# Two-layer conditioned transformer with latent attention, pooling, Fourier mixing and MLPs

A Trainium2 kernel in Tile, and a series of changes to it. Each change is traced through the code, then its result is given.

The kernel runs a two-layer diffusion transformer on 256 tokens of width 2048, with layer 0 mixing tokens by latent attention plus pooling and layer 1 by a Fourier transform. Weights stream from DRAM through six `W` slots, ScalarE and VectorE split most of them into high and low `F32R` parts, and TensorE accumulates the products in eight PSUM banks. Activations live in 36 shared slots of `ap`, and the residual stream `x` stays in SBUF throughout. Most modulation vectors are computed on VectorE, with their weight rows fetched by `load` at the rate set in `pace` and completed vectors recorded in `whole`. `manual_schedule` keeps SP and PE in written order; the tile framework supplies the slots and the semaphores.

## The inputs

The reference program's inputs, by name, type and shape:

~~~text
x: float32 [1, 256, 2048]
c: float32 [1, 2048]
ctx: float32 [1, 256, 2048]
c_ctx: float32 [2048]
w_mod: float32 [2, 2048, 12288]
b_mod: float32 [2, 12288]
norm1: float32 [2, 2048]
norm2: float32 [2, 2048]
w_in: float32 [1, 2048, 1856]
q_norm: float32 [1, 512]
w_uq: float32 [1, 512, 1536]
kv_norm: float32 [1, 256]
w_ukv: float32 [1, 256, 2048]
w_pool: float32 [1, 4, 256, 256]
pool_scale: float32 [1, 1024]
w_out_even: float32 [1, 2048, 2048]
w_out_odd: float32 [1, 2048, 2048]
w_mlp1: float32 [2, 2048, 8192]
w_mlp2: float32 [2, 8192, 2048]
final_norm: float32 [2048]
~~~

## The kernel

This version passes the check below.

~~~python
import math
from contextlib import ExitStack
import numpy as np
import concourse.bass as bass
import concourse.tile as tile
from concourse import mybir
from concourse._compat import with_exitstack
F32 = mybir.dt.float32
F32R = mybir.dt.float32r
AF = mybir.ActivationFunctionType
ALU = mybir.AluOpType
AX = mybir.AxisListType
P = 128
T = 256
D = 2048
NB = D // P
DFF = 8192
NH = 8
NP = NH // 2
QR = 512
KVR = 256
EPS = 1e-6
FIRST = T / math.sqrt(T * 512)
SCALE = 192 ** -0.5
WINDOWS = (2, 4, 8, 16)
LATE = 2
V_N1 = (0, 16)
V_N2 = (32, 48)
V_FN = 64
V_QN = 80
V_KN = 84
V_PS = 86
V_BM = (94, 190)
V_END = 286
@with_exitstack
def hybrid_dit(ctx: ExitStack, tc: tile.TileContext, xT, ctxT, c2, cb_in, vecs, wmod_s, wmod0, wmod1,
               w_kq, w_pl, w_uq, w_ukv, w_pool, w_oe, w_oo, w1, w2,
               rope, band, ident_in, sel_in, dftc, dftn, out):
    nc = tc.nc
    ctx.enter_context(tc.manual_schedule(engines={mybir.EngineType.SP, mybir.EngineType.PE}))
    cp = ctx.enter_context(tc.tile_pool(name="cp", bufs=1))
    wp = ctx.enter_context(tc.tile_pool(name="wp", bufs=6))
    hp = ctx.enter_context(tc.tile_pool(name="hp", bufs=6))
    ap = ctx.enter_context(tc.tile_pool(name="ap", bufs=36))
    sp = ctx.enter_context(tc.tile_pool(name="sp", bufs=8))
    sq = ctx.enter_context(tc.tile_pool(name="sq", bufs=2))
    tp = ctx.enter_context(tc.tile_pool(name="tp", bufs=4))
    pp = ctx.enter_context(tc.tile_pool(name="pp", bufs=8, space=bass.MemoryType.PSUM))
    def unit(name="u"):
        return ap.tile([P, 512], F32R, name=name, tag="a")
    def funit(name="fu"):
        return ap.tile([P, 512], F32, name=name, tag="a")
    def scr(name="s"):
        return sp.tile([P, T], F32, name=name, tag="s")
    def stat(name):
        return sq.tile([P, T], F32, name=name, tag="st")
    def bank(name="mm"):
        return pp.tile([P, 512], F32, name=name, tag="mm")
    def tiny(n, name="t"):
        return tp.tile([P, 16], F32, name=name, tag=name)[:, :n]
    def half(b, i):
        return b[:, i * T:(i + 1) * T]
    def mm(o, l, r, start, stop):
        nc.tensor.matmul(o, l, r, start=start, stop=stop, skip_group_check=True)
    todo, late = [], []
    pace = [0.0, 0.0]
    whole = set()
    def mod_vector(l, which, norm=None):
        src = wmod0[which - 2] if l == 0 else wmod1[which]
        for j in range(NB):
            todo.append((l, which, norm, j, src[j]))
    def mod_step():
        l, which, norm, j, src = todo.pop(0)
        w = wp.tile([P, 2048], F32, name="W", tag="W")
        nc.sync.dma_start(w, src)
        late.append((w, l, which, norm, j))
    def mod_sums():
        while late:
            w, l, which, norm, j = late.pop(0)
            nc.vector.scalar_tensor_tensor(w, w, 1.0, cb, ALU.mult, ALU.mult,
                                           accum_out=mods[l][:, which, j:j + 1])
            if j == NB - 1:
                whole.add((l, which))
                v = mods[l][:, which]
                b = V_BM[l] + which * NB
                nc.vector.tensor_tensor(v, v, vec[:, b:b + NB], ALU.add)
                if norm is not None:
                    scales(mods[l], which, norm)
    def mod_rest():
        while todo:
            mod_step()
            mod_sums()
        mod_sums()
        pace[1] = 0.0
    def load(src, n=2048):
        mod_sums()
        w = wp.tile([P, 2048], F32, name="W", tag="W")
        nc.sync.dma_start(w[:, :n], src)
        pace[1] += pace[0]
        while pace[1] >= 1 and todo:
            pace[1] -= 1
            mod_step()
        return w
    def split(w, lo, n, nn):
        h = hp.tile([P, 1024], F32R, name="H", tag="H")
        l = hp.tile([P, 1024], F32R, name="L", tag="L")
        nc.scalar.copy(h[:, :n], w[:, lo:lo + n])
        nc.vector.tensor_tensor(l[:, :n], w[:, lo:lo + n], h.bitcast(F32)[:, :n], ALU.subtract)
        return [(h[:, i:i + nn], l[:, i:i + nn]) for i in range(0, n, nn)]
    def split_act(u, src, n=T):
        nc.scalar.copy(u[:, :n], src)
        nc.vector.tensor_tensor(u[:, n:2 * n], src, u.bitcast(F32)[:, :n], ALU.subtract)
    def split_pair(h, l, src):
        nc.scalar.copy(h, src)
        nc.vector.tensor_tensor(l, src, h.bitcast(F32), ALU.subtract)
    def wide(ps, wts, j, acts, first, last):
        js = slice(j * P, (j + 1) * P)
        n = len(wts)
        for k, (h, l) in enumerate(wts):
            mm(ps, h[:, js], acts[k], first and k == 0, False)
            mm(ps[:, T:], l[:, js], acts[k][:, :T], False, last and k == n - 1)
    def narrow(o, wts, j, acts, first, last):
        js = slice(j * P, (j + 1) * P)
        n = len(wts)
        for k, (h, l) in enumerate(wts):
            mm(o, h[:, js], acts[k][:, :T], first and k == 0, False)
            mm(o, h[:, js], acts[k][:, T:], False, False)
            mm(o, l[:, js], acts[k][:, :T], False, last and k == n - 1)
    def plain(o, wts, j, acts, first, last):
        js = slice(j * P, (j + 1) * P)
        n = len(wts)
        for k, w in enumerate(wts):
            mm(o, w[:, js], acts[k], first and k == 0, last and k == n - 1)
    def linear(tiles, acts, evac, nb=4, slim=False, drain=False):
        if slim:
            banks = [bank() for _ in range(nb // 2)]
            ps = [half(banks[j // 2], j % 2) for j in range(nb)]
        else:
            ps = [bank() for _ in range(nb)]
        for i, (srcs, k0) in enumerate(tiles):
            for s, src in enumerate(srcs):
                w = load(src)
                final = i == len(tiles) - 1
                for k in (0, 2):
                    wts = split(w, k * 512, 1024, 512)
                    first, last = i == 0 and k == 0, final and k == 2
                    part = acts[k0 + k:k0 + k + 2]
                    if drain and final:
                        if k == 0:
                            held = wts
                            yield
                            continue
                        wts, part = held + wts, acts[k0:k0 + 4]
                    for j in range(4):
                        o = ps[4 * s + j]
                        if slim:
                            narrow(o, wts, j, part, first and j % 2 == 0, last and j % 2 == 1)
                        else:
                            wide(o, wts, j, part, first, last)
                        if last and not slim:
                            evac(4 * s + j, o)
                        elif last and j % 2:
                            evac(4 * s + j - 1, ps[4 * s + j - 1])
                            evac(4 * s + j, o)
                    yield
    def run(steps):
        for _ in steps:
            pass
    def weave(main, filler):
        for n in main:
            for _ in range(n):
                next(filler, None)
        run(filler)
    def sumsq(acc, src, first):
        if first:
            nc.scalar.square(acc, src)
        else:
            q = scr("q")
            nc.scalar.square(q, src)
            nc.vector.tensor_tensor(acc, acc, q, ALU.add)
    def token_sums(ps, src, n, first, last, nb=2):
        for b in range(nb):
            mm(ps[:, b:b + 1], src[:, b * P:(b + 1) * P], ones[n], first and b == 0, last and b == nb - 1)
    def rstd(ps, nb=2, first=False):
        v, s, r, a = (tiny(4, m)[:, :nb] for m in ("va", "sd", "rr", "nw"))
        if first:
            nc.scalar.activation(s, ps[:, :nb], AF.Sqrt, bias=eps)
        nc.vector.tensor_scalar(v, ps[:, :nb], EPS, None, ALU.add)
        if not first:
            nc.scalar.activation(s, v, AF.Sqrt)
        nc.vector.reciprocal(r, s)
        nc.vector.tensor_tensor(a, r, r, ALU.mult)
        nc.vector.scalar_tensor_tensor(a, a, -0.5, v, ALU.mult, ALU.mult)
        nc.vector.scalar_tensor_tensor(r, a, 1.5, r, ALU.add, ALU.mult)
        return r
    def rstd_of(parts):
        ps = bank("var")
        for i, a in enumerate(parts):
            token_sums(ps, a, D, i == 0, i == len(parts) - 1)
        return rstd(ps, 2, len(parts) > 1)
    def spread(r, nb=2):
        o = bank("rb")
        for b in range(nb):
            d = scr("dg")[:, :P]
            nc.vector.tensor_scalar(d, ident, r[:, b:b + 1], None, ALU.mult)
            mm(o[:, b * P:(b + 1) * P], one, d, True, True)
        return o[:, :nb * P]
    def modulated(src, r, scol, bcol):
        u = unit("h")
        t = scr("xr")
        nc.vector.scalar_tensor_tensor(t, src, scol, r, ALU.mult, ALU.mult)
        nc.scalar.activation(u[:, :T], t, AF.Identity, bias=bcol)
        nc.vector.scalar_tensor_tensor(u[:, T:], t, bcol, u.bitcast(F32)[:, :T], ALU.add, ALU.subtract)
        return u
    def scales(m, which, norm, lo=0, n=NB):
        v = m[:, which, lo:lo + n]
        nc.vector.scalar_tensor_tensor(v, v, 1.0, vec[:, norm + lo:norm + lo + n], ALU.add, ALU.mult)
    def renorm(acc, l, wsc, wsh):
        assert (l, wsc) in whole and (l, wsh) in whole
        r = spread(rstd_of(acc))
        return [modulated(x[:, i], r, mods[l][:, wsc, i:i + 1], mods[l][:, wsh, i:i + 1]) for i in range(NB)]
    c2s = cp.tile([P, 32], F32, name="c2s")
    nc.sync.dma_start(c2s, c2)
    one = cp.tile([P, P], F32, name="one")
    nc.gpsimd.memset(one, 1.0)
    own = cp.tile([P, 2], F32, name="own")
    nc.gpsimd.memset(own, 0.0)
    nc.gpsimd.memset(own[:64, 0:1], 1.0)
    nc.gpsimd.memset(own[64:, 1:2], 1.0)
    eps = cp.tile([P, 1], F32, name="eps")
    nc.gpsimd.memset(eps, EPS)
    ones = {}
    for n in (D, QR, KVR):
        ones[n] = cp.tile([P, 1], F32, name=f"ones{n}")
        nc.gpsimd.memset(ones[n], 1.0 / n)
    vec = cp.tile([P, V_END], F32, name="vec")
    ident = cp.tile([P, P], F32, name="ident")
    sel = cp.tile([P, 2], F32, name="sel")
    cb = cp.tile([P, D], F32, name="cb")
    x = cp.tile([P, NB, T], F32, name="x")
    mods = [cp.tile([P, 6, NB], F32, name=f"mods{l}") for l in range(2)]
    cmod = cp.tile([P, 2, NB], F32, name="cmod")
    def column(i):
        return vec[:, i:i + 1]
    csil = cp.tile([P, 2, NB], F32, name="csil")
    nc.scalar.activation(csil.rearrange("p a b -> p (a b)"), c2s, AF.Silu)
    cstf = funit("cstf").rearrange("p (k s) -> p k s", s=32)
    nc.gpsimd.memset(cstf, 0.0)
    nc.vector.tensor_copy(cstf[:, :, 0], csil[:, 0])
    nc.vector.tensor_copy(cstf[:, :, 1], csil[:, 1])
    def start_tile(row, g, which, kh):
        w = load(wmod_s[which * 8 + g, kh])
        o = half(row, 1 - which)
        for kb in range(8):
            j = 32 * (kb % 4)
            mm(o[j:j + 32], cstf[:, 8 * kh + kb, :], w[:, kb * T:(kb + 1) * T],
               which == 1 and kh == 0 and kb < 4, which == 0 and kh == 1 and kb > 3)
    def start_columns(row, g):
        rs = funit("rows")
        nc.scalar.copy(rs, row)
        tr = bank("mtr")
        for which in (1, 0):
            for j in range(2):
                i = 2 * which + j
                lo = (1 - which) * T + j * P
                mm(tr[:, 2 * i:2 * i + 2], rs[:, lo:lo + P], sel, True, True)
        trv = tr[:, :8].rearrange("p (w j s) -> p w j s", w=2, s=2)
        b = vec[:, V_BM[0]:V_BM[0] + 2 * NB].rearrange("p (w n) -> p w n", n=NB)[:, :, 2 * g:2 * g + 2]
        for m, s in ((cmod, 1), (mods[0], 0)):
            nc.vector.tensor_tensor(m[:, 0:2, 2 * g:2 * g + 2], trv[:, :, :, s], b, ALU.add)
            scales(m, 1, V_N1[0], 2 * g, 2)
    qa = [bank(f"qa{i}") for i in range(2)]
    ka = [bank(f"ka{i}") for i in range(3)]
    pu0 = [bank(f"pu{tb}") for tb in range(2)]
    hx, hc, cx = [], [], []
    def by_token(us, k, h, l):
        for tb in range(2):
            ts, tl = slice(tb * P, (tb + 1) * P), slice(T + tb * P, T + (tb + 1) * P)
            mm(us[tb], hx[k][:, ts], h, k == 0, False)
            mm(us[tb], hx[k][:, ts], l, False, False)
            mm(us[tb], hx[k][:, tl], h, False, k == NB - 1)
    def latents(g, wkq, wpl):
        for k in (2 * g, 2 * g + 1):
            hc.append(modulated(cx[k // 2][:, k % 2], rc, cmod[:, 1, k:k + 1], cmod[:, 0, k:k + 1]))
            hx.append(modulated(x[:, k], rx, mods[0][:, 1, k:k + 1], mods[0][:, 0, k:k + 1]))
        kv = split(wkq, 0, 768, 384)
        wq = split(wkq, 768, 1024, 512)
        pl = split(wpl, 1024 * (g % 2), 1024, 512)
        for n in range(2):
            k = 2 * g + n
            h, l = kv[n]
            for j in range(3):
                js = slice(j * P, (j + 1) * P)
                for s, u in enumerate((hc[k], hx[k])):
                    o = half(ka[j], s)
                    mm(o, h[:, js], u[:, :T], k == 0 and s == 0, False)
                    mm(o, h[:, js], u[:, T:], False, False)
                    mm(o, l[:, js], u[:, :T], False, k == NB - 1 and s == 1)
            for j in range(4):
                narrow(half(qa[j // 2], j % 2), wq[n:n + 1], j, hx[k:k + 1], k == 0 and j % 2 == 0,
                       k == NB - 1 and j % 2 == 1)
            yield
            by_token(pu0, k, *pl[n])
            yield
    accs = [stat("accx"), stat("accc")]
    wide_ = hp.tile([P, 1024], F32, name="sqx", tag="L")
    for i in range(0, NB, 4):
        v = x[:, i:i + 4]
        nc.sync.dma_start(v, xT[:, i:i + 4])
        v = v.rearrange("p a b -> p (a b)")
        if i == 0:
            nc.scalar.square(wide_, v)
        else:
            q = hp.tile([P, 1024], F32, name="sq", tag="H")
            nc.scalar.square(q, v)
            nc.vector.tensor_tensor(wide_, wide_, q, ALU.add)
    nc.vector.tensor_tensor(wide_[:, :512], wide_[:, :512], wide_[:, 512:], ALU.add)
    nc.vector.tensor_tensor(accs[0], wide_[:, :T], wide_[:, T:2 * T], ALU.add)
    wide_ = hp.tile([P, 512], F32, name="sqc", tag="L")
    for i in range(0, NB, 2):
        cx.append(funit("cx").rearrange("p (a b) -> p a b", b=T))
        nc.sync.dma_start(cx[-1], ctxT[:, i:i + 2])
        v = cx[-1].rearrange("p a b -> p (a b)")
        if i == 0:
            nc.scalar.square(wide_, v)
        else:
            q = hp.tile([P, 512], F32, name="sq", tag="H")
            nc.scalar.square(q, v)
            nc.vector.tensor_tensor(wide_, wide_, q, ALU.add)
    nc.vector.tensor_tensor(accs[1], wide_[:, :T], wide_[:, T:2 * T], ALU.add)
    nc.sync.dma_start(vec, vecs)
    nc.sync.dma_start(sel, sel_in)
    nc.sync.dma_start(ident, ident_in)
    norms = [rstd_of([a]) for a in accs]
    rxc = funit("rxc")
    rx, rc = half(rxc, 0), half(rxc, 1)
    nc.scalar.copy(rx, spread(norms[0]))
    nc.scalar.copy(rc, spread(norms[1]))
    lat = iter(())
    for g in range(8):
        row = bank("mrow")
        for which in (1, 0):
            for kh in range(2):
                start_tile(row, g, which, kh)
            next(lat, None)
        if g % 2 == 0:
            wpl = load(w_pl[0, g // 2])
        wkq = load(w_kq[g], 1792)
        start_columns(row, g)
        run(lat)
        lat = latents(g, wkq, wpl)
    nc.sync.dma_start(cb, cb_in)
    nc.scalar.activation(cb, cb, AF.Silu)
    run(lat)
    ropet = funit("ropet")
    nc.sync.dma_start(ropet.rearrange("p (a b) -> p a b", b=T), rope)
    bandt = [funit(f"band{i}") for i in range(4)]
    for i in range(4):
        nc.sync.dma_start(bandt[i], band[:, i])
    mod_vector(0, 2)
    mod_vector(0, 4, V_N2[0])
    mod_vector(0, 3)
    pace[0] = 1.75
    mixed = []
    def residual(l, which, stats, slim=False):
        def at(ng):
            def evac(j, ps):
                i = 4 * ng + j
                if (l, which) not in whole:
                    mod_sums()
                assert (l, which) in whole
                g = mods[l][:, which, i:i + 1]
                if not slim:
                    t = scr("rt")
                    nc.scalar.mul(t, half(ps, 1), g)
                nc.vector.scalar_tensor_tensor(x[:, i], ps[:, :T], g, x[:, i], ALU.mult, ALU.add)
                if not slim:
                    nc.vector.tensor_tensor(x[:, i], x[:, i], t, ALU.add)
                if stats is not None and i < NB - LATE:
                    sumsq(stats[0], x[:, i], i == 0)
                elif stats is not None:
                    stats.append(scr("late"))
                    nc.scalar.square(stats[-1], x[:, i])
                if stats is not None and (l, which) == (1, 5):
                    nc.scalar.mul(x[:, i], x[:, i], column(V_FN + i))
            return evac
        return at
    def pooling():
        ut = [[funit("ut") for hf in range(2)] for tb in range(2)]
        for tb in range(2):
            nc.scalar.copy(ut[tb][0], pu0[tb])
        us = [bank(f"pu{tb}") for tb in range(2)]
        for kt in range(4):
            w = load(w_pl[1, kt])
            for i in range(2):
                for n, (h, l) in enumerate(split(w, 1024 * i, 1024, 512)):
                    by_token(us, 4 * kt + 2 * i + n, h, l)
                yield
        for tb in range(2):
            nc.scalar.copy(ut[tb][1], us[tb])
        yield
        pooled = []
        for g in range(4):
            ps = bank("pl")
            for j in range(2):
                fs = slice((g % 2) * T + j * P, (g % 2) * T + (j + 1) * P)
                for tb in range(2):
                    mm(half(ps, j), ut[tb][g // 2][:, fs], half(bandt[g], tb), j == 0 and tb == 0, j == 1 and tb == 1)
            pooled.append(funit("pl"))
            nc.scalar.copy(pooled[g], ps)
            if g % 2:
                yield
        w = load(w_pool)
        for g in range(4):
            ps = bank("po")
            for j in range(2):
                plain(half(ps, j), [w[:, k * 256:(k + 1) * 256] for k in (2 * g, 2 * g + 1)], j,
                      [half(pooled[g], 0), half(pooled[g], 1)], j == 0, j == 1)
            for j in range(2):
                u = unit("mx")
                sc, o = column(V_PS + 2 * g + j), half(ps, j)
                nc.scalar.mul(u[:, :T], o, sc)
                nc.vector.scalar_tensor_tensor(u[:, T:], o, sc, u.bitcast(F32)[:, :T], ALU.mult, ALU.subtract)
                mixed.append(u)
            if g % 2:
                yield
        for ng in range(4):
            yield from linear([((w_oe[ng, kt],), 4 * kt - 8) for kt in (2, 3)], mixed,
                              residual(0, 2, None, True)(ng), 4, True)
    attn = []
    def rotary(s):
        r = scr("rot")
        nc.vector.stream_shuffle(r, s, list(range(16, 32)) + list(range(16)))
        nc.vector.tensor_tensor(s, s, half(ropet, 0), ALU.mult)
        nc.vector.tensor_tensor(r, r, half(ropet, 1), ALU.mult)
        nc.vector.tensor_tensor(s, s, r, ALU.add)
    def attention():
        squares = []
        for b in ka[:2] + qa:
            squares.append(funit("lq"))
            nc.scalar.square(squares[-1], b)
        yield 1
        var = bank("var")
        for j in range(2):
            token_sums(var, squares[j], KVR, j == 0, j == 1, 4)
        sk = rstd(var, 4)
        var = bank("var")
        for j in range(4):
            token_sums(var, half(squares[2 + j // 2], j % 2), QR, j == 0, j == 3)
        sq_ = rstd(var)
        yield 1
        rk, rq = funit("rk"), scr("rq")
        nc.scalar.copy(rk, spread(sk, 4))
        nc.scalar.copy(rq, spread(sq_))
        kvh, kvl, ql = [], [], []
        for j in range(2):
            f = funit("kvf")
            nc.vector.scalar_tensor_tensor(f, ka[j], column(V_KN + j), rk, ALU.mult, ALU.mult)
            kvh.append(unit("kvh"))
            kvl.append(unit("kvl"))
            split_pair(kvh[j], kvl[j], f)
        for j in range(4):
            f = scr("ql")
            nc.vector.scalar_tensor_tensor(f, half(qa[j // 2], j % 2), column(V_QN + j), rq,
                                           ALU.mult, ALU.mult)
            ql.append(unit("qls"))
            split_act(ql[j], f)
        kr = funit("kr")
        nc.scalar.copy(kr, ka[2])
        rotary(half(kr, 1))
        krh, krl = unit("krh"), unit("krl")
        split_pair(krh, krl, kr)
        yield 2
        def project(pr):
            w = load(w_ukv[pr], 1024)
            wkv = split(w, 0, 1024, 512)
            kn, vt = [], []
            for j in range(2):
                js = slice(j * P, (j + 1) * P)
                ps = bank("kn")
                for k in range(2):
                    h, l = wkv[k]
                    mm(ps, h[:, js], kvh[k], k == 0, False)
                    mm(ps, h[:, js], kvl[k], False, False)
                    mm(ps, l[:, js], kvh[k], False, k == 1)
                kn.append((unit("knh"), unit("knl")))
                split_pair(*kn[j], ps)
            w = load(w_uq[pr], 1536)
            wuq = split(w, 0, 768, 384) + split(w, 768, 768, 384)
            ps = bank("qr")
            narrow(half(ps, 0), wuq, 2, ql, True, True)
            f = scr("qr")
            nc.scalar.copy(f, half(ps, 0))
            rotary(f)
            qr = (unit("qrh"), unit("qrl"))
            for j in range(2):
                nc.scalar.mul(half(qr[0], j), f, own[:, j:j + 1])
                nc.vector.scalar_tensor_tensor(half(qr[1], j), f, own[:, j:j + 1], half(qr[0], j).bitcast(F32),
                                               ALU.mult, ALU.subtract)
            ps = bank("qn")
            for j in range(2):
                narrow(half(ps, j), wuq, j, ql, j == 0, j == 1)
            qn = (unit("qnh"), unit("qnl"))
            split_pair(*qn, ps)
            for tb in range(2):
                ps = bank("v")
                for i in range(2):
                    ts = slice((2 * tb + i) * P, (2 * tb + i + 1) * P)
                    for k in range(2):
                        h, l = wkv[k]
                        mm(half(ps, i), kvh[k][:, ts], h[:, T:], k == 0 and i == 0, False)
                        mm(half(ps, i), kvl[k][:, ts], h[:, T:], False, False)
                        mm(half(ps, i), kvh[k][:, ts], l[:, T:], False, k == 1 and i == 1)
                vt.append(funit("v"))
                nc.scalar.copy(vt[tb], ps)
            return qn, qr, kn, vt
        def scores(head):
            (qn, qr, kn, vt), j = head
            got = []
            for qb in range(2):
                ps = bank("sc")
                qs = slice(j * T + qb * P, j * T + (qb + 1) * P)
                for (qh, ql_), (kh, kl) in ((qn, kn[j]), (qr, (krh, krl))):
                    mm(ps, qh[:, qs], kh, kh is kn[j][0], False)
                    mm(ps, qh[:, qs], kl, False, False)
                    mm(ps, ql_[:, qs], kh, False, kh is krh)
                mx, sm, rs = tiny(1, "mx"), tiny(1, "sm"), tiny(1, "rc")
                nc.vector.reduce_max(mx, ps, axis=AX.X)
                nc.vector.tensor_scalar(mx, mx, -SCALE, None, ALU.mult)
                p = funit("p")
                nc.scalar.activation(p, ps, AF.Exp, bias=mx, scale=SCALE, accum_out=sm)
                nc.vector.reciprocal(rs, sm)
                nc.scalar.mul(p, p, rs)
                got.append(p)
            return got
        def turned(ps_):
            us = []
            for kk in range(2):
                tr = bank("tr")
                for i in range(2):
                    for qb in range(2):
                        kb = 2 * kk + i
                        nc.tensor.transpose(tr[:, i * T + qb * P:i * T + (qb + 1) * P],
                                            ps_[qb][:, kb * P:(kb + 1) * P], ident)
                us.append(funit("pu"))
                nc.scalar.copy(us[-1], tr)
            return us
        def values(head, us):
            (qn, qr, kn, vt), j = head
            ps = bank("pv")
            o = half(ps, 0)
            for kb in range(4):
                vs = slice((kb % 2) * T + j * P, (kb % 2) * T + (j + 1) * P)
                mm(o, vt[kb // 2][:, vs], half(us[kb // 2], kb % 2), kb == 0, kb == 3)
            a = unit("at")
            split_act(a, o)
            attn.append(a)
        pair = project(0)
        yield 1
        p = scores((pair, 0))
        yield 2
        for h in range(NH):
            us = turned(p)
            head = (pair, h % 2)
            if h < NH - 1:
                if h % 2:
                    pair = project(h // 2 + 1)
                    yield 1
                p = scores((pair, (h + 1) % 2))
            else:
                yield 1
            values(head, us)
            yield 2
    weave(attention(), pooling())
    acc = [stat("acc0")]
    for ng in range(4):
        run(linear([((w_oe[ng, kt],), 4 * kt) for kt in (0, 1)], attn, residual(0, 2, acc, True)(ng), 4, True, ng == 3))
    mod_rest()
    pace[0] = 0.0
    h = renorm(acc, 0, 4, 3)
    def mlp(l, h, acc, paces):
        count = [0]
        def paced(steps):
            for i, _ in enumerate(steps):
                if i % 2:
                    count[0] += 1
                    pace[0] = next(p for n, p in paces if count[0] < n)
        for ch in range(4):
            hid = []
            def evac(j, ps):
                b, s = scr("b"), scr("g")
                nc.scalar.copy(b, half(ps, 1))
                nc.vector.tensor_tensor(s, half(ps, 0), b, ALU.add)
                r, f = scr("rl"), scr("hd")
                nc.scalar.activation(r, s, AF.Relu)
                nc.scalar.square(f, r)
                u = unit("hid")
                split_act(u, f)
                hid.append(u)
            for ng in range(4):
                paced(linear([((w1[l, 4 * ch + ng, kt],), 4 * kt) for kt in range(4)], h, evac))
            for ng in range(4):
                end = ch == 3 and ng == 3
                paced(linear([((w2[l, ch, ng, kt],), 4 * kt) for kt in range(4)], hid,
                             residual(l, 5, acc if ch == 3 else None, end)(ng), 4, end, end))
    mod_vector(0, 5)
    mod_vector(1, 1, V_N1[1])
    mod_vector(1, 0)
    mod_vector(1, 2)
    mod_vector(1, 4, V_N2[1])
    mod_vector(1, 3)
    acc = [stat("acc1")]
    mlp(0, h, acc, ((7, 0.0), (18, 1.5), (126, 0.7), (999, 0.0)))
    wc = load(dftc)
    cw = []
    for i in range(4):
        cw.append((unit("ch"), unit("cl")))
        split_pair(*cw[i], wc[:, i * 512:(i + 1) * 512])
    wn = load(dftn, 1024)
    assert (1, 1) in whole and (1, 0) in whole
    h = []
    for i in range(NB):
        u, g = unit("h"), mods[1][:, 1, i:i + 1]
        nc.scalar.mul(u[:, :T], x[:, i], g)
        nc.vector.scalar_tensor_tensor(u[:, T:], x[:, i], g, u.bitcast(F32)[:, :T], ALU.mult, ALU.subtract)
        h.append(u)
    pos = []
    freq = []
    shifts = tiny(12, "sft")
    def tables(r):
        for i in range(4):
            u, w, c = unit("pos"), wn[:, i * T:(i + 1) * T], r[:, i % 2:i % 2 + 1]
            nc.scalar.mul(u[:, :T], w, c)
            nc.vector.scalar_tensor_tensor(u[:, T:], w, c, u.bitcast(F32)[:, :T], ALU.mult, ALU.subtract)
            pos.append(u)
    def shifted():
        ps = bank("sf")
        for o, lo, m in ((ps[:, :4], 0, P), (ps[:, 4:8], P, P), (ps[:1, 8:12], T, 1)):
            for k in range(4):
                mm(o, wc[:, k * 512 + lo:k * 512 + lo + m], mods[1][:, 0, k:NB:4], lo == 0 and k == 0, k == 3)
        nc.scalar.mul(shifts[:, :8], ps[:, :8], FIRST)
        nc.scalar.mul(shifts[:, 8:12], ps[:, :4], FIRST)
        nc.scalar.mul(shifts[:1, 8:12], ps[:1, 8:12], FIRST)
    def channels(g):
        st = []
        for th in range(2):
            hs, ls = slice(th * P, (th + 1) * P), slice(T + th * P, T + (th + 1) * P)
            ps = bank("f1")
            for k in range(4):
                u = h[4 * g + k]
                wh, wl = cw[k]
                mm(ps, u[:, hs], wh, k == 0, False)
                mm(ps, u[:, hs], wl, False, False)
                mm(ps, u[:, ls], wh, False, k == 3)
            ah = hp.tile([P, 640], F32R, name="ah", tag="H")
            al = hp.tile([P, 640], F32R, name="al", tag="L")
            nc.scalar.copy(ah[:, :512], ps)
            nc.scalar.copy(ah[:, 513:640], ps[:, 1:P])
            nc.scalar.copy(ah[:, 512:513], ps[:, 256:257])
            nc.vector.tensor_tensor(al[:, :512], ps, ah.bitcast(F32)[:, :512], ALU.subtract)
            nc.vector.tensor_copy(al[:, 513:640], al.bitcast(F32)[:, 1:P])
            nc.vector.tensor_copy(al[:, 512:513], al.bitcast(F32)[:, 256:257])
            nc.vector.memset(ah.bitcast(F32)[:, 256:257], 0.0)
            nc.vector.memset(al.bitcast(F32)[:, 256:257], 0.0)
            st.append((ah, al))
        return st
    def positions(st):
        def part(o, lo, which, first):
            for th in range(2):
                ah, al = st[th]
                u = pos[2 * which + th]
                ls = slice(lo, lo + P)
                mm(o, ah[:, ls], u[:, :T], first and th == 0, False)
                mm(o, ah[:, ls], u[:, T:], False, False)
                mm(o, al[:, ls], u[:, :T], False, th == 1)
        p0, p1, pm = bank("p0"), bank("p1"), bank("pm")
        part(half(p0, 0), 0, 0, True)
        part(half(p0, 1), 256, 1, False)
        part(half(pm, 0), 512, 0, True)
        part(half(p1, 0), 128, 0, True)
        part(half(p1, 1), 384, 1, False)
        q0, q1 = scr("q0"), scr("q1")
        nc.scalar.copy(q0, half(p0, 1))
        nc.scalar.copy(q1, half(p1, 1))
        g = len(freq) // 4
        for a, b, op, c in ((p0, q0, ALU.subtract, 0), (p1, q1, ALU.subtract, 4), (pm, q0, ALU.add, 8),
                            (p1, q1, ALU.add, 4)):
            f = scr("ff")
            nc.vector.tensor_tensor(f, half(a, 0), b, op)
            nc.vector.tensor_tensor(f[:, :1], f[:, :1], shifts[:, c + g:c + g + 1], ALU.add)
            freq.append(unit("fr"))
            split_act(freq[-1], f)
    st = [channels(0)]
    r = rstd_of(acc)
    tables(r)
    st.append(channels(1))
    shifted()
    for g in range(2, 4):
        st.append(channels(g))
        positions(st[g - 2])
    positions(st[2])
    st = st[3]
    acc = [stat("acc2")]
    for ng in range(4):
        steps = linear([((w_oo[ng, kt],), 4 * kt) for kt in range(4)], freq, residual(1, 2, acc, ng == 3)(ng),
                       4, ng == 3, ng == 3)
        if ng == 0:
            for _ in range(4):
                next(steps)
            positions(st)
        run(steps)
    mod_rest()
    h = renorm(acc, 1, 4, 3)
    mod_vector(1, 5)
    acc = [stat("acc3")]
    mlp(1, h, acc, ((9, 0.0), (999, 1.7)))
    r = spread(rstd_of(acc))
    for i in range(0, NB, 2):
        o = funit("o").rearrange("p (a b) -> p a b", b=T)
        nc.vector.tensor_tensor(o, x[:, i:i + 2], r[:, None, :].to_broadcast([P, 2, T]), ALU.mult)
        nc.sync.dma_start(out[:, i:i + 2], o)
def _cols(v):
    return v.reshape(-1, P).T
def _pack(w, nn=512, nk=4):
    k, n = w.shape
    t = w.reshape(k // (P * nk), nk, P, n // nn, nn).transpose(3, 0, 2, 1, 4)
    return np.ascontiguousarray(t).reshape(n // nn, k // (P * nk), P, nk * nn)
def _tables():
    n = np.arange(T)
    inv = 10000.0 ** (-2.0 * np.arange(16) / 32)
    inv = inv.astype(np.float32)
    ang = np.concatenate([np.tile((n // 64)[:, None].astype(np.float32) * inv, (1, 2)),
                          np.tile((n % 64)[:, None].astype(np.float32) * inv, (1, 2))], 1)
    sign = np.tile(np.repeat([-1.0, 1.0], 16), 2)
    rope = np.stack([np.tile(np.cos(ang).T, (2, 1)), np.tile((np.sin(ang) * sign).T, (2, 1))], 1)
    band = []
    for w in WINDOWS:
        lo, hi = np.clip(n - w // 2, 0, T), np.clip(n + w // 2, 0, T)
        m = ((n[:, None] >= lo) & (n[:, None] < hi)) / (hi - lo) - np.eye(T)
        band.append(m.reshape(2, P, T).transpose(1, 0, 2).reshape(P, 2 * T))
    band = np.stack(band, 1)
    c = np.arange(512)[:, None].astype(np.float64)
    k = np.arange(512)[None]
    dft = np.where(k <= 256, np.cos(2 * np.pi * ((c * k) % 512) / 512),
                   np.sin(2 * np.pi * ((c * (k - 256)) % 512) / 512))
    dftc = dft.reshape(4, P, 512).transpose(1, 0, 2).reshape(P, 2048)
    a = 2 * np.pi * (np.outer(n, n) % T) / T
    s = 1.0 / math.sqrt(T * 512)
    dftn = np.stack([np.cos(a) * s, np.sin(a) * s]).reshape(2, 2, P, T).transpose(2, 0, 1, 3).reshape(P, 1024)
    sel = np.zeros((P, 2))
    sel[0::32, 0] = sel[1::32, 1] = 1
    return [np.ascontiguousarray(t, dtype=np.float32) for t in (rope, band, np.eye(P), sel, dftc, dftn)]
def _layout(x, c, ctx, c_ctx, w_mod, b_mod, norm1, norm2, w_in, q_norm, w_uq, kv_norm, w_ukv,
            w_pool, pool_scale, w_out_even, w_out_odd, w_mlp1, w_mlp2, final_norm):
    a = {}
    a["xT"] = x[0].T.reshape(NB, P, T).transpose(1, 0, 2)
    a["ctxT"] = ctx[0].T.reshape(NB, P, T).transpose(1, 0, 2)
    a["c2"] = np.concatenate([_cols(c[0]), _cols(c_ctx)], 1)
    a["cb"] = np.broadcast_to(c, (P, D))
    a["vecs"] = np.concatenate([_cols(v) for v in (
        norm1[0], norm1[1], norm2[0], norm2[1], final_norm, q_norm[0], kv_norm[0], pool_scale[0],
        b_mod[0], b_mod[1])], 1)
    a["wmod_s"] = _pack(w_mod[0][:, :2 * D], T, 8)
    a["wmod0"] = w_mod[0][:, 2 * D:].T.reshape(4, NB, P, D)
    a["wmod1"] = w_mod[1].T.reshape(6, NB, P, D)
    wi = w_in[0]
    a["w_kq"] = np.concatenate([
        _pack(np.concatenate([wi[:, 512:832], wi[:, 768:832]], 1), 384, 2)[0], _pack(wi[:, :512], 512, 2)[0]], 2)
    a["w_pl"] = _pack(wi[:, 832:])
    uq = w_uq[0].reshape(QR, NP, 2, 192)
    uq = np.concatenate([uq[..., :128].reshape(QR, NP, 256), uq[..., 128:].reshape(QR, NP, 128)], 2)
    a["w_uq"] = _pack(uq.reshape(QR, NP * 384), 384)[:, 0]
    ukv = w_ukv[0].reshape(KVR, NP, 2, 2, 128).transpose(0, 1, 3, 2, 4).reshape(KVR, NP * 512)
    a["w_ukv"] = _pack(ukv, 512, 2)[:, 0]
    a["w_pool"] = w_pool[0].reshape(8, P, 256).transpose(1, 0, 2).reshape(P, 2048)
    a["w_oe"] = _pack(w_out_even[0])
    f = np.arange(P)
    perm = np.concatenate([g * 512 + np.concatenate([f, P + f, np.where(f == 0, 256, 512 - f), 384 - f])
                           for g in range(4)])
    a["w_oo"] = _pack(w_out_odd[0][perm])
    a["w1"] = np.stack([_pack(w_mlp1[l]) for l in range(2)])
    a["w2"] = np.stack([np.stack([_pack(w_mlp2[l][i * D:(i + 1) * D]) for i in range(4)]) for l in range(2)])
    for name, t in zip(("rope", "band", "ident", "sel", "dftc", "dftn"), _tables()):
        a[name] = t
    return {n: np.ascontiguousarray(t) for n, t in a.items()}
def kernel(**inputs):
    import concourse.bacc as _bacc
    from concourse.bass_utils import run_bass_kernel_spmd as _run
    arrays = _layout(**{n: np.asarray(t) for n, t in inputs.items()})
    nc = _bacc.Bacc("TRN2", target_bir_lowering=False, num_devices=1)
    args = [nc.dram_tensor(f"in_{n}", t.shape, mybir.dt.from_np(t.dtype), kind="ExternalInput").ap()
            for n, t in arrays.items()]
    args.append(nc.dram_tensor("out_t", (P, NB, T), F32, kind="ExternalOutput").ap())
    with tile.TileContext(nc) as tc:
        hybrid_dit(tc, *args)
    r = _run(nc, [{f"in_{n}": t for n, t in arrays.items()}], core_ids=[0])
    got = r.results[0]["out_t"].reshape(P, NB, T)
    return np.ascontiguousarray(got.transpose(1, 0, 2).reshape(D, T).T).reshape(1, T, D)
~~~

## The check

Each version is built for the chip and then run in the instruction-level simulator with its race detector on. The run must end, and the outputs must be finite and agree with the reference within bounds. A version can fail by a data race (a PSUM bank conflict among them), a semaphore race, a deadlock, NaN or inf, wrong values, a read of memory that it has not written, or a refusal by the build. The simulator fills memory that was never written with NaN and refuses most reads of bytes that still belong to an earlier tile. Tile gives a tile its slot at its first write; tiles of one tag take their slots in the order in which the code first writes them, while other ready work may be reordered; a deadlock over slots is found when the kernel is built.

## Change 1, to the kernel above

This one passes the check and is taken as given; a later change starts from it.

~~~diff
--- before.py
+++ after.py
@@ -366,8 +366,6 @@
         def at(ng):
             def evac(j, ps):
                 i = 4 * ng + j
-                if (l, which) not in whole:
-                    mod_sums()
                 assert (l, which) in whole
                 g = mods[l][:, which, i:i + 1]
                 if not slim:
~~~

## Change 2, on top of change 1

~~~diff
--- before.py
+++ after.py
@@ -62,7 +62,7 @@
         return b[:, i * T:(i + 1) * T]
     def mm(o, l, r, start, stop):
         nc.tensor.matmul(o, l, r, start=start, stop=stop, skip_group_check=True)
-    todo, late = [], []
+    todo = []
     pace = [0.0, 0.0]
     whole = set()
     def mod_vector(l, which, norm=None):
@@ -73,27 +73,20 @@
         l, which, norm, j, src = todo.pop(0)
         w = wp.tile([P, 2048], F32, name="W", tag="W")
         nc.sync.dma_start(w, src)
-        late.append((w, l, which, norm, j))
-    def mod_sums():
-        while late:
-            w, l, which, norm, j = late.pop(0)
-            nc.vector.scalar_tensor_tensor(w, w, 1.0, cb, ALU.mult, ALU.mult,
-                                           accum_out=mods[l][:, which, j:j + 1])
-            if j == NB - 1:
-                whole.add((l, which))
-                v = mods[l][:, which]
-                b = V_BM[l] + which * NB
-                nc.vector.tensor_tensor(v, v, vec[:, b:b + NB], ALU.add)
-                if norm is not None:
-                    scales(mods[l], which, norm)
+        nc.vector.scalar_tensor_tensor(w, w, 1.0, cb, ALU.mult, ALU.mult,
+                                       accum_out=mods[l][:, which, j:j + 1])
+        if j == NB - 1:
+            whole.add((l, which))
+            v = mods[l][:, which]
+            b = V_BM[l] + which * NB
+            nc.vector.tensor_tensor(v, v, vec[:, b:b + NB], ALU.add)
+            if norm is not None:
+                scales(mods[l], which, norm)
     def mod_rest():
         while todo:
             mod_step()
-            mod_sums()
-        mod_sums()
         pace[1] = 0.0
     def load(src, n=2048):
-        mod_sums()
         w = wp.tile([P, 2048], F32, name="W", tag="W")
         nc.sync.dma_start(w[:, :n], src)
         pace[1] += pace[0]
@@ -193,9 +186,16 @@
         nc.vector.scalar_tensor_tensor(a, a, -0.5, v, ALU.mult, ALU.mult)
         nc.vector.scalar_tensor_tensor(r, a, 1.5, r, ALU.add, ALU.mult)
         return r
-    def rstd_of(parts):
+    def awake(acts, n):
+        if n:
+            o = bank("wk")
+            for i in range(n):
+                mm(o, acts[i][:, :P], acts[i], i == 0, i == n - 1)
+    def rstd_of(parts, acts=(), n=0):
         ps = bank("var")
         for i, a in enumerate(parts):
+            if i == 1:
+                awake(acts, n)
             token_sums(ps, a, D, i == 0, i == len(parts) - 1)
         return rstd(ps, 2, len(parts) > 1)
     def spread(r, nb=2):
~~~

The change drops `late` and `mod_sums`, issues each modulation sum inside `mod_step` right after its DMA, and adds an `awake` helper that does nothing at its default count. Two things are to be checked: whether the six `W` slots are always released in an order that lets each later `W` DMA start, and whether every `(l, which)` is in `whole` before `evac` or `renorm` asserts it.

`load` writes one `W` tile and `mod_step` then writes at most two more, since `pace[1]` stays below 2.75 while `todo` has entries. Each of those has one reader, the `scalar_tensor_tensor` written right after its DMA, which needs only that DMA and `cb`. At any `W` DMA, at most two earlier tiles have readers written later: `wpl` and `wkq` at the start; the weight just loaded and, in `weave`, the tile `pooling` keeps across a yield; `wc` when `wn` arrives before the Fourier step. The arriving tile makes three of six slots. Every other tile is released by instructions already written, so no DMA waits on itself.

`whole.add((l, which))` now runs inside the sixteenth `mod_step` of a vector. For `(0, 2)` that is the tenth load in `weave` (17.5 at 1.75 each), while the first `evac` follows the thirteenth. For `(0, 5)` it is load 18 of its `mlp`, for `(1, 5)` load 19, and both first `w2` `evac`s come in load 20. `(1, 2)` ends at entry 64 of the 92 taken in the first `mlp`. `mod_rest` empties `todo` before each `renorm`, which covers which = 4 and 3.

Verdict: it passes the check.

Result: the version passed the check.

## Change 3, on top of change 2

~~~diff
--- before.py
+++ after.py
@@ -186,16 +186,9 @@
         nc.vector.scalar_tensor_tensor(a, a, -0.5, v, ALU.mult, ALU.mult)
         nc.vector.scalar_tensor_tensor(r, a, 1.5, r, ALU.add, ALU.mult)
         return r
-    def awake(acts, n):
-        if n:
-            o = bank("wk")
-            for i in range(n):
-                mm(o, acts[i][:, :P], acts[i], i == 0, i == n - 1)
-    def rstd_of(parts, acts=(), n=0):
+    def rstd_of(parts):
         ps = bank("var")
         for i, a in enumerate(parts):
-            if i == 1:
-                awake(acts, n)
             token_sums(ps, a, D, i == 0, i == len(parts) - 1)
         return rstd(ps, 2, len(parts) > 1)
     def spread(r, nb=2):
@@ -244,7 +237,7 @@
         return vec[:, i:i + 1]
     csil = cp.tile([P, 2, NB], F32, name="csil")
     nc.scalar.activation(csil.rearrange("p a b -> p (a b)"), c2s, AF.Silu)
-    cstf = funit("cstf").rearrange("p (k s) -> p k s", s=32)
+    cstf = cp.tile([P, 16, 32], F32, name="cstf")
     nc.gpsimd.memset(cstf, 0.0)
     nc.vector.tensor_copy(cstf[:, :, 0], csil[:, 0])
     nc.vector.tensor_copy(cstf[:, :, 1], csil[:, 1])
~~~

The change deletes the unused `awake` helper and its arguments, and allocates `cstf` as its own tile in `cp` instead of taking a slot of `ap`. Two things are to be checked: whether all SBUF pools, with `cstf` added to `cp`, fit within the usable bytes of a partition, and whether the new `cstf` shape gives `start_tile` the same `[P, 32]` slices.

In the version it starts from, `cp` holds `x` at 16,384 bytes per partition, `cb` at 8,192, `vec` at 1,152, the two `mods` at 768, `one` and `ident` at 1,024, `c2s`, `cmod` and `csil` at 384, and six tiny tiles padded to 32 bytes each: 28,096. The new `cstf` is 16 × 32 × 4 = 2,048 bytes, so `cp` grows to 30,144. `ap` does not shrink, because `bufs=36` still reserves 73,728.

`wp` takes 6 × 8,192 = 49,152, `hp` two tags of 6 × 4,096 = 49,152, `sp` 8,192 and `sq` 2,048. With `cp` and `ap` that is 212,416. The Trainium skill's page "SBUF — State Buffer" leaves about 208 KiB, or 212,992 bytes, after the DMA scratch. At most 576 bytes remain for `tp`, which has eight tags (`va`, `sd`, `rr`, `nw`, `mx`, `sm`, `rc`, `sft`) of four 64-byte tiles: 2,048.

The shape is harmless: `cstf[:, 8 * kh + kb, :]` is still a `[P, 32]` slice of 16 such blocks. The build cannot place `tp`.

Verdict: the build refuses it.

Result: the version was refused by the build.

~~~text
ValueError: Not enough space for pool "tp" with 2 kb per partition, max_allocated=0 in MemoryType.SB. There was 0.40625 kb per partition left
  Pool allocated at kernel.py:47
  line 786, in kernel: hybrid_dit(tc, *args)
~~~

## Change 4, to the kernel above

~~~diff
--- before.py
+++ after.py
@@ -33,7 +33,7 @@
 V_BM = (94, 190)
 V_END = 286
 @with_exitstack
-def hybrid_dit(ctx: ExitStack, tc: tile.TileContext, xT, ctxT, c2, cb_in, vecs, wmod_s, wmod0, wmod1,
+def hybrid_dit(ctx: ExitStack, tc: tile.TileContext, xT, ctxT, c2, cb_in, vecs, wmod_s, wmod_r, wmod0, wmod1,
                w_kq, w_pl, w_uq, w_ukv, w_pool, w_oe, w_oo, w1, w2,
                rope, band, ident_in, sel_in, dftc, dftn, out):
     nc = tc.nc
@@ -244,7 +244,7 @@
         return vec[:, i:i + 1]
     csil = cp.tile([P, 2, NB], F32, name="csil")
     nc.scalar.activation(csil.rearrange("p a b -> p (a b)"), c2s, AF.Silu)
-    cstf = funit("cstf").rearrange("p (k s) -> p k s", s=32)
+    cstf = cp.tile([P, 16, 32], F32, name="cstf")
     nc.gpsimd.memset(cstf, 0.0)
     nc.vector.tensor_copy(cstf[:, :, 0], csil[:, 0])
     nc.vector.tensor_copy(cstf[:, :, 1], csil[:, 1])
@@ -359,8 +359,34 @@
         nc.sync.dma_start(bandt[i], band[:, i])
     mod_vector(0, 2)
     mod_vector(0, 4, V_N2[0])
-    mod_vector(0, 3)
     pace[0] = 1.75
+    def mod_rows():
+        for ng in range(4):
+            row = bank("mrow")
+            for i in range(4):
+                w = wp.tile([P, 2048], F32, name="W", tag="W")
+                nc.sync.dma_start(w, wmod_r[2 * ng + i // 2, i % 2])
+                for kb in range(8):
+                    j = 32 * (kb % 4)
+                    mm(half(row, i // 2)[j:j + 32], cstf[:, 8 * (i % 2) + kb, :], w[:, kb * T:(kb + 1) * T],
+                       i == 0 and kb < 4, i == 3 and kb > 3)
+                yield
+            rs = funit("rows")
+            nc.scalar.copy(rs, row)
+            yield
+            tr = bank("mtr")
+            for j in range(4):
+                mm(tr[:, 2 * j:2 * j + 2], rs[:, j * P:(j + 1) * P], sel, True, True)
+            b = V_BM[0] + 3 * NB + 4 * ng
+            nc.vector.tensor_tensor(mods[0][:, 3, 4 * ng:4 * ng + 4],
+                                    tr[:, :8].rearrange("p (j s) -> p j s", s=2)[:, :, 0], vec[:, b:b + 4], ALU.add)
+        whole.add((0, 3))
+    def beside(main, other, skip):
+        for i, n in enumerate(main):
+            if i >= skip:
+                next(other, None)
+            yield n
+        run(other)
     mixed = []
     def residual(l, which, stats, slim=False):
         def at(ng):
@@ -424,6 +450,7 @@
                 mixed.append(u)
             if g % 2:
                 yield
+        pace[0] = 1.0
         for ng in range(4):
             yield from linear([((w_oe[ng, kt],), 4 * kt - 8) for kt in (2, 3)], mixed,
                               residual(0, 2, None, True)(ng), 4, True)
@@ -571,7 +598,7 @@
                 yield 1
             values(head, us)
             yield 2
-    weave(attention(), pooling())
+    weave(attention(), beside(pooling(), mod_rows(), 3))
     acc = [stat("acc0")]
     for ng in range(4):
         run(linear([((w_oe[ng, kt],), 4 * kt) for kt in (0, 1)], attn, residual(0, 2, acc, True)(ng), 4, True, ng == 3))
@@ -761,6 +788,7 @@
         norm1[0], norm1[1], norm2[0], norm2[1], final_norm, q_norm[0], kv_norm[0], pool_scale[0],
         b_mod[0], b_mod[1])], 1)
     a["wmod_s"] = _pack(w_mod[0][:, :2 * D], T, 8)
+    a["wmod_r"] = _pack(w_mod[0][:, 3 * D:4 * D], T, 8)
     a["wmod0"] = w_mod[0][:, 2 * D:].T.reshape(4, NB, P, D)
     a["wmod1"] = w_mod[1].T.reshape(6, NB, P, D)
     wi = w_in[0]
~~~

The change computes modulation vector `(0, 3)` with TensorE in `mod_rows`, run beside `pooling`, and moves `cstf` into `cp`. Two things are to be checked: whether the SBUF pools still fit in a partition with `cstf` in `cp` and `ap` at 36 slots, and whether the `W` slots that `mod_rows` takes without calling `mod_sums` always become free alongside tiles waiting in `late`.

`cstf = cp.tile([P, 16, 32], F32, name="cstf")` adds 2,048 bytes per partition to `cp`, whose other tiles (`x` 16,384, `cb` 8,192, and 3,520 for the rest) sum to 28,096. The pools opened next are `wp` 49,152, `hp` 49,152, `ap` still 36 × 2,048 = 73,728, `sp` 8,192 and `sq` 2,048. With `cp` at 30,144 the sum is 212,416 of the about 212,800 bytes usable in a partition. `tp`, the last SBUF pool, needs eight tags × four slots × 64 bytes = 2,048, and only about 400 are left.

The `W` slots are not what breaks. A `load` leaves at most two tiles in `late`, and `pooling` holds at most one weight across a yield. A `mod_rows` tile arriving beside those three is the fourth of six, and its eight matmuls are written directly after its DMA. The next `load` calls `mod_sums` before it takes a slot, so the `late` tiles get their reader first.

The slot order would close, but `tp` has no room, so the build stops at that pool.

Verdict: the build refuses it.

Result: the version was refused by the build.

~~~text
ValueError: Not enough space for pool "tp" with 2 kb per partition, max_allocated=0 in MemoryType.SB. There was 0.40625 kb per partition left
  Pool allocated at kernel.py:47
  line 823, in kernel: hybrid_dit(tc, *args)
~~~

## Change 5, on top of change 2

~~~diff
--- before.py
+++ after.py
@@ -33,7 +33,7 @@
 V_BM = (94, 190)
 V_END = 286
 @with_exitstack
-def hybrid_dit(ctx: ExitStack, tc: tile.TileContext, xT, ctxT, c2, cb_in, vecs, wmod_s, wmod0, wmod1,
+def hybrid_dit(ctx: ExitStack, tc: tile.TileContext, xT, ctxT, c2, cb_in, vecs, wmod_s, wmod_r, wmod0, wmod1,
                w_kq, w_pl, w_uq, w_ukv, w_pool, w_oe, w_oo, w1, w2,
                rope, band, ident_in, sel_in, dftc, dftn, out):
     nc = tc.nc
@@ -62,7 +62,7 @@
         return b[:, i * T:(i + 1) * T]
     def mm(o, l, r, start, stop):
         nc.tensor.matmul(o, l, r, start=start, stop=stop, skip_group_check=True)
-    todo = []
+    todo, late = [], []
     pace = [0.0, 0.0]
     whole = set()
     def mod_vector(l, which, norm=None):
@@ -186,16 +186,9 @@
         nc.vector.scalar_tensor_tensor(a, a, -0.5, v, ALU.mult, ALU.mult)
         nc.vector.scalar_tensor_tensor(r, a, 1.5, r, ALU.add, ALU.mult)
         return r
-    def awake(acts, n):
-        if n:
-            o = bank("wk")
-            for i in range(n):
-                mm(o, acts[i][:, :P], acts[i], i == 0, i == n - 1)
-    def rstd_of(parts, acts=(), n=0):
+    def rstd_of(parts):
         ps = bank("var")
         for i, a in enumerate(parts):
-            if i == 1:
-                awake(acts, n)
             token_sums(ps, a, D, i == 0, i == len(parts) - 1)
         return rstd(ps, 2, len(parts) > 1)
     def spread(r, nb=2):
@@ -359,8 +352,34 @@
         nc.sync.dma_start(bandt[i], band[:, i])
     mod_vector(0, 2)
     mod_vector(0, 4, V_N2[0])
-    mod_vector(0, 3)
     pace[0] = 1.75
+    def mod_rows():
+        for ng in range(4):
+            row = bank("mrow")
+            for i in range(4):
+                w = wp.tile([P, 2048], F32, name="W", tag="W")
+                nc.sync.dma_start(w, wmod_r[2 * ng + i // 2, i % 2])
+                for kb in range(8):
+                    j = 32 * (kb % 4)
+                    mm(half(row, i // 2)[j:j + 32], cstf[:, 8 * (i % 2) + kb, :], w[:, kb * T:(kb + 1) * T],
+                       i == 0 and kb < 4, i == 3 and kb > 3)
+                yield
+            rs = funit("rows")
+            nc.scalar.copy(rs, row)
+            yield
+            tr = bank("mtr")
+            for j in range(4):
+                mm(tr[:, 2 * j:2 * j + 2], rs[:, j * P:(j + 1) * P], sel, True, True)
+            b = V_BM[0] + 3 * NB + 4 * ng
+            nc.vector.tensor_tensor(mods[0][:, 3, 4 * ng:4 * ng + 4],
+                                    tr[:, :8].rearrange("p (j s) -> p j s", s=2)[:, :, 0], vec[:, b:b + 4], ALU.add)
+        whole.add((0, 3))
+    def beside(main, other, skip):
+        for i, n in enumerate(main):
+            if i >= skip:
+                next(other, None)
+            yield n
+        run(other)
     mixed = []
     def residual(l, which, stats, slim=False):
         def at(ng):
@@ -422,6 +441,7 @@
                 mixed.append(u)
             if g % 2:
                 yield
+        pace[0] = 1.0
         for ng in range(4):
             yield from linear([((w_oe[ng, kt],), 4 * kt - 8) for kt in (2, 3)], mixed,
                               residual(0, 2, None, True)(ng), 4, True)
@@ -569,7 +589,7 @@
                 yield 1
             values(head, us)
             yield 2
-    weave(attention(), pooling())
+    weave(attention(), beside(pooling(), mod_rows(), 3))
     acc = [stat("acc0")]
     for ng in range(4):
         run(linear([((w_oe[ng, kt],), 4 * kt) for kt in (0, 1)], attn, residual(0, 2, acc, True)(ng), 4, True, ng == 3))
@@ -759,6 +779,7 @@
         norm1[0], norm1[1], norm2[0], norm2[1], final_norm, q_norm[0], kv_norm[0], pool_scale[0],
         b_mod[0], b_mod[1])], 1)
     a["wmod_s"] = _pack(w_mod[0][:, :2 * D], T, 8)
+    a["wmod_r"] = _pack(w_mod[0][:, 3 * D:4 * D], T, 8)
     a["wmod0"] = w_mod[0][:, 2 * D:].T.reshape(4, NB, P, D)
     a["wmod1"] = w_mod[1].T.reshape(6, NB, P, D)
     wi = w_in[0]
~~~

The change computes modulation vector `(0, 3)` with TensorE in `mod_rows`, run beside `pooling`, keeps `cstf` in `ap`, and removes `awake`. Two things are to be checked: whether the 36 slots of `ap` suffice without a circular wait while `cstf` stays live until the last `mod_rows` matmul, and whether the eight `pp` banks suffice while `mrow` is held across yields.

`cstf` keeps one `ap` slot until the last `mod_rows` matmul. After `project(0)` the live tiles are 8 `hx`, 4 `bandt`, 2 `ut`, `ropet`, `cstf`, 4 `kvh`/`kvl`, 4 `ql`, 2 `krh`/`krl` and its own 10: exactly 36. The `by_token` matmuls of pooling step 5 free two `hx` for the two `p` of the first `scores`. `project(2)` starts from 27 (`ropet`, `cstf`, 8 `mixed`, 4, 4 and 2 latents, 2 old `vt`, 2 `us`, 3 `attn`), so its second `vt` copy is the 37th and waits. PE's next matmuls, in `linear`, `mod_rows`, `scores` and `values`, do not read that tile. `scores` frees the two `kn[0]` tiles and `values` 2 `us` and 2 old `vt`; the waiting `vt` and two `p` bring the count to 33, and `at` to 34. In the following `turned`, the two `pu` copies bring it to at most 36, and the second bank of transposes frees both `p` tiles.

`mod_rows` begins at pooling step 4, when `ka`, `qa` and `pu0` have been evacuated. Across yields only two banks of `us` or of `linear`, plus `mrow`, stay open. Around the wait above, one `v`, two `sc` and one `pv` join them: at most seven of eight, so `scores` and `values` get their banks and the wait ends. Nine loads at 1.75 and the tenth at 1.0 make 16.75, so `(0, 2)` is still in `whole` before its first `evac`.

Verdict: it passes the check.

Result: the version passed the check.

## Change 6, to the kernel above

~~~diff
--- before.py
+++ after.py
@@ -33,7 +33,7 @@
 V_BM = (94, 190)
 V_END = 286
 @with_exitstack
-def hybrid_dit(ctx: ExitStack, tc: tile.TileContext, xT, ctxT, c2, cb_in, vecs, wmod_s, wmod0, wmod1,
+def hybrid_dit(ctx: ExitStack, tc: tile.TileContext, xT, ctxT, c2, cb_in, vecs, wmod_s, wmod_r, wmod0, wmod1,
                w_kq, w_pl, w_uq, w_ukv, w_pool, w_oe, w_oo, w1, w2,
                rope, band, ident_in, sel_in, dftc, dftn, out):
     nc = tc.nc
@@ -41,7 +41,7 @@
     cp = ctx.enter_context(tc.tile_pool(name="cp", bufs=1))
     wp = ctx.enter_context(tc.tile_pool(name="wp", bufs=6))
     hp = ctx.enter_context(tc.tile_pool(name="hp", bufs=6))
-    ap = ctx.enter_context(tc.tile_pool(name="ap", bufs=36))
+    ap = ctx.enter_context(tc.tile_pool(name="ap", bufs=35))
     sp = ctx.enter_context(tc.tile_pool(name="sp", bufs=8))
     sq = ctx.enter_context(tc.tile_pool(name="sq", bufs=2))
     tp = ctx.enter_context(tc.tile_pool(name="tp", bufs=4))
@@ -244,7 +244,7 @@
         return vec[:, i:i + 1]
     csil = cp.tile([P, 2, NB], F32, name="csil")
     nc.scalar.activation(csil.rearrange("p a b -> p (a b)"), c2s, AF.Silu)
-    cstf = funit("cstf").rearrange("p (k s) -> p k s", s=32)
+    cstf = cp.tile([P, 16, 32], F32, name="cstf")
     nc.gpsimd.memset(cstf, 0.0)
     nc.vector.tensor_copy(cstf[:, :, 0], csil[:, 0])
     nc.vector.tensor_copy(cstf[:, :, 1], csil[:, 1])
@@ -359,8 +359,34 @@
         nc.sync.dma_start(bandt[i], band[:, i])
     mod_vector(0, 2)
     mod_vector(0, 4, V_N2[0])
-    mod_vector(0, 3)
     pace[0] = 1.75
+    def mod_rows():
+        for ng in range(4):
+            row = bank("mrow")
+            for i in range(4):
+                w = wp.tile([P, 2048], F32, name="W", tag="W")
+                nc.sync.dma_start(w, wmod_r[2 * ng + i // 2, i % 2])
+                for kb in range(8):
+                    j = 32 * (kb % 4)
+                    mm(half(row, i // 2)[j:j + 32], cstf[:, 8 * (i % 2) + kb, :], w[:, kb * T:(kb + 1) * T],
+                       i == 0 and kb < 4, i == 3 and kb > 3)
+                yield
+            rs = funit("rows")
+            nc.scalar.copy(rs, row)
+            yield
+            tr = bank("mtr")
+            for j in range(4):
+                mm(tr[:, 2 * j:2 * j + 2], rs[:, j * P:(j + 1) * P], sel, True, True)
+            b = V_BM[0] + 3 * NB + 4 * ng
+            nc.vector.tensor_tensor(mods[0][:, 3, 4 * ng:4 * ng + 4],
+                                    tr[:, :8].rearrange("p (j s) -> p j s", s=2)[:, :, 0], vec[:, b:b + 4], ALU.add)
+        whole.add((0, 3))
+    def beside(main, other, skip):
+        for i, n in enumerate(main):
+            if i >= skip:
+                next(other, None)
+            yield n
+        run(other)
     mixed = []
     def residual(l, which, stats, slim=False):
         def at(ng):
@@ -424,6 +450,7 @@
                 mixed.append(u)
             if g % 2:
                 yield
+        pace[0] = 1.0
         for ng in range(4):
             yield from linear([((w_oe[ng, kt],), 4 * kt - 8) for kt in (2, 3)], mixed,
                               residual(0, 2, None, True)(ng), 4, True)
@@ -571,7 +598,7 @@
                 yield 1
             values(head, us)
             yield 2
-    weave(attention(), pooling())
+    weave(attention(), beside(pooling(), mod_rows(), 3))
     acc = [stat("acc0")]
     for ng in range(4):
         run(linear([((w_oe[ng, kt],), 4 * kt) for kt in (0, 1)], attn, residual(0, 2, acc, True)(ng), 4, True, ng == 3))
@@ -761,6 +788,7 @@
         norm1[0], norm1[1], norm2[0], norm2[1], final_norm, q_norm[0], kv_norm[0], pool_scale[0],
         b_mod[0], b_mod[1])], 1)
     a["wmod_s"] = _pack(w_mod[0][:, :2 * D], T, 8)
+    a["wmod_r"] = _pack(w_mod[0][:, 3 * D:4 * D], T, 8)
     a["wmod0"] = w_mod[0][:, 2 * D:].T.reshape(4, NB, P, D)
     a["wmod1"] = w_mod[1].T.reshape(6, NB, P, D)
     wi = w_in[0]
~~~

The change computes modulation vector `(0, 3)` with TensorE in `mod_rows`, run beside `pooling`, moves `cstf` into `cp`, and cuts `ap` to 35 slots. Two things are to be checked: whether 35 slots of `ap` cover the tiles live at once in `attention`, `pooling` and `mod_rows`, and whether the SBUF pools with `cstf` in `cp` fit in a partition.

After `project(0)` the live `ap` tiles are 8 `hx`, 4 `bandt`, 2 `ut`, `ropet`, 4 `kvh`/`kvl`, 4 `ql`, 2 `krh`/`krl` and its own 10: exactly 35. The `by_token` matmuls of pooling step 5 free two `hx` for the two `p` of the first `scores`. `project(2)` starts from 26 (`ropet`, 8 `mixed`, 10 latent tiles, 2 old `vt`, 2 `us`, 3 `attn`), so its second `vt` is the 36th and its copy waits. PE runs on through `linear`, `mod_rows`, the two `sc` banks and `values`, none of which reads it. With `mrow`, two `linear` banks, `v`, two `sc` and `pv`, seven of eight banks are open. `scores` frees the two `kn[0]` slots and `values` four; the waiting `vt` and two `p` make 32, and `at` 33. In the next `turned`, the two `pu` copies make at most 35, and the second set of transposes frees both `p` tiles.

Each `rs` of `mod_rows` meets at most 28 other tiles. Later, `mlp` holds 16 `h` and 16 `hid`, and the Fourier step 8 `cw` and 16 `h`.

In SBUF, `cp` is 30,144 with `cstf`, `wp` and `hp` 49,152 each, `ap` 71,680, `sp` 8,192, `sq` and `tp` 2,048 each: 212,416 bytes, below the about 212,800 usable. Both places hold.

Verdict: it passes the check.

Result: the version passed the check.
